# A change to a kernel

A Trainium2 kernel in Tile. Each change is traced through the code before it is run; then its result is given, and at the end why.

## The reference

~~~python
import jax, jax.numpy as jnp
from jax import lax
import numpy as np
D_MODEL = 1024
BATCH = 1
SEQ = 2048
DEPTH = 1
D_MIX = D_MODEL
HEAD_DIM = 64
D_CONV = D_MIX // 4
CONV_GROUPS = D_CONV // HEAD_DIM
D_SGU = D_MIX // 4
SGU_HEADS = D_SGU // HEAD_DIM
D_SB = D_MIX - D_CONV - D_SGU
SB_HEADS = D_SB // HEAD_DIM
D_IN = 2 * D_CONV + 2 * D_SGU + 3 * D_SB
CONV_K = 31
CHUNK = 128
Q_BLOCK = 128
FFN_CONV_K = 3
D_FF = ((8 * D_MODEL // 3 + 127) // 128) * 128
EPS = 1e-6
kernel_name = "hybrid_conv_sgu_stickbreak_block"
def _rms(x):
    xf = x.astype(jnp.float32)
    return xf * lax.rsqrt(jnp.mean(xf * xf, axis=-1, keepdims=True) + EPS)
def rmsnorm(x, g):
    return (_rms(x) * g.astype(jnp.float32)).astype(x.dtype)
def layernorm(x, g, b):
    xf = x.astype(jnp.float32)
    mu = jnp.mean(xf, axis=-1, keepdims=True)
    var = jnp.mean(jnp.square(xf - mu), axis=-1, keepdims=True)
    y = (xf - mu) * lax.rsqrt(var + EPS)
    return (y * g.astype(jnp.float32) + b.astype(jnp.float32)).astype(x.dtype)
def causal_dwconv(x, w, b):
    c = x.shape[-1]
    k = w.shape[0]
    y = lax.conv_general_dilated(
        x, w[:, None, :].astype(x.dtype), window_strides=(1,), padding=[(k - 1, 0)],
        dimension_numbers=("NWC", "WIO", "NWC"), feature_group_count=c)
    return y + b.astype(x.dtype)
def conformer_conv(a_val, a_gate, conv_w, conv_b, ln_g, ln_b):
    h = a_val * jax.nn.sigmoid(a_gate)
    h = causal_dwconv(h, conv_w, conv_b)
    h = layernorm(h, ln_g, ln_b)
    return jax.nn.silu(h)
def chunked_sgu(u, v, ln_g, ln_b, w_s, b_s):
    bsz, s, c = u.shape
    u = jax.nn.gelu(u, approximate=False)
    v = layernorm(jax.nn.gelu(v, approximate=False), ln_g, ln_b)
    v = v.reshape(bsz, s // CHUNK, CHUNK, SGU_HEADS, HEAD_DIM)
    mask = jnp.tril(jnp.ones((CHUNK, CHUNK), dtype=bool))
    ws = jnp.where(mask[None], w_s, 0.0).astype(v.dtype)
    mixed = jnp.einsum("hts,bnshd->bnthd", ws, v)
    mixed = mixed + b_s.T.astype(v.dtype)[None, None, :, :, None]
    return u * mixed.reshape(bsz, s, c)
def stick_breaking_attention(q, k, v):
    bsz, s, h, d = q.shape
    scale = d ** -0.5
    q = q.transpose(0, 2, 1, 3)
    k = k.transpose(0, 2, 1, 3)
    v = v.transpose(0, 2, 1, 3)
    outs = []
    for i in range(s // Q_BLOCK):
        q0 = i * Q_BLOCK
        n = q0 + Q_BLOCK
        qb = q[:, :, q0:n]
        kb = k[:, :, :n]
        vb = v[:, :, :n]
        z = jnp.einsum("bhqd,bhkd->bhqk", qb, kb).astype(jnp.float32) * scale
        t_pos = q0 + jnp.arange(Q_BLOCK)[:, None]
        s_pos = jnp.arange(n)[None, :]
        mask = s_pos < t_pos
        log_1m_beta = jnp.where(mask, -jax.nn.softplus(z), 0.0)
        log_beta = -jax.nn.softplus(-z)
        log_a = log_beta + lax.cumsum(log_1m_beta, axis=3, reverse=True) - log_1m_beta
        a = jnp.where(mask, jnp.exp(log_a), 0.0)
        outs.append(jnp.einsum("bhqk,bhkd->bhqd", a.astype(vb.dtype), vb))
    o = jnp.concatenate(outs, axis=2).transpose(0, 2, 1, 3)
    return o.reshape(bsz, s, h * d)
def setup_inputs(seed: int = 0) -> dict:
    key = jax.random.key(seed)
    ks = jax.random.split(key, 20)
    f32 = jnp.float32
    def nrm(k, shape, scale):
        return jax.random.normal(k, shape, f32) * scale
    return {
        "x": nrm(ks[0], (BATCH, SEQ, D_MODEL), 1.0),
        "g_mix": 1.0 + nrm(ks[1], (DEPTH, D_MODEL), 0.02),
        "w_in": nrm(ks[2], (DEPTH, D_MODEL, D_IN), D_MODEL ** -0.5),
        "conv_w": nrm(ks[3], (DEPTH, CONV_K, D_CONV), CONV_K ** -0.5),
        "conv_b": nrm(ks[4], (DEPTH, D_CONV), 0.02),
        "conv_ln_g": 1.0 + nrm(ks[5], (DEPTH, D_CONV), 0.02),
        "conv_ln_b": nrm(ks[6], (DEPTH, D_CONV), 0.02),
        "sgu_ln_g": 1.0 + nrm(ks[7], (DEPTH, D_SGU), 0.02),
        "sgu_ln_b": nrm(ks[8], (DEPTH, D_SGU), 0.02),
        "sgu_w": nrm(ks[9], (DEPTH, SGU_HEADS, CHUNK, CHUNK), 0.5 * CHUNK ** -0.5),
        "sgu_b": 1.0 + nrm(ks[10], (DEPTH, SGU_HEADS, CHUNK), 0.02),
        "g_out": 1.0 + nrm(ks[11], (DEPTH, D_MIX), 0.02),
        "w_out": nrm(ks[12], (DEPTH, D_MIX, D_MODEL), D_MIX ** -0.5),
        "g_ffn": 1.0 + nrm(ks[13], (DEPTH, D_MODEL), 0.02),
        "w_up": nrm(ks[14], (DEPTH, D_MODEL, 2 * D_FF), D_MODEL ** -0.5),
        "ffn_conv_w": nrm(ks[15], (DEPTH, FFN_CONV_K, 2 * D_FF), FFN_CONV_K ** -0.5),
        "ffn_conv_b": nrm(ks[16], (DEPTH, 2 * D_FF), 0.02),
        "w_down": nrm(ks[17], (DEPTH, D_FF, D_MODEL), D_FF ** -0.5),
        "g_final": 1.0 + nrm(ks[18], (D_MODEL,), 0.02),
    }
def reference(x, g_mix, w_in, conv_w, conv_b, conv_ln_g, conv_ln_b, sgu_ln_g, sgu_ln_b,
              sgu_w, sgu_b, g_out, w_out, g_ffn, w_up, ffn_conv_w, ffn_conv_b, w_down,
              g_final):
    bsz, s, _ = x.shape
    splits = np.cumsum([D_CONV, D_CONV, D_SGU, D_SGU, D_SB, D_SB]).tolist()
    for l in range(DEPTH):
        h = rmsnorm(x, g_mix[l])
        p = h @ w_in[l]
        a_val, a_gate, b_u, b_v, c_q, c_k, c_v = jnp.split(p, splits, axis=-1)
        y_a = conformer_conv(a_val, a_gate, conv_w[l], conv_b[l], conv_ln_g[l], conv_ln_b[l])
        y_b = chunked_sgu(b_u, b_v, sgu_ln_g[l], sgu_ln_b[l], sgu_w[l], sgu_b[l])
        hs = (bsz, s, SB_HEADS, HEAD_DIM)
        y_c = stick_breaking_attention(c_q.reshape(hs), c_k.reshape(hs), c_v.reshape(hs))
        y = jnp.concatenate([_rms(y_a), _rms(y_b), _rms(y_c)], axis=-1)
        y = (y * g_out[l].astype(jnp.float32)).astype(x.dtype)
        x = x + y @ w_out[l]
        h = rmsnorm(x, g_ffn[l])
        up = causal_dwconv(h @ w_up[l], ffn_conv_w[l], ffn_conv_b[l])
        gate, val = jnp.split(up, 2, axis=-1)
        x = x + (jax.nn.silu(gate) * val) @ w_down[l]
    return rmsnorm(x, g_final)
_first_inputs = setup_inputs
def setup_inputs(seed=0):
    import zlib
    import numpy as np
    out = dict(_first_inputs(seed))
    spreads = {}
    factors = {'g_mix': 2.998,
     'conv_b': 4.015,
     'conv_ln_g': 5.863,
     'conv_ln_b': 7.034,
     'sgu_ln_g': 8.0,
     'sgu_ln_b': 8.0,
     'sgu_b': 8.0,
     'g_out': 3.72,
     'g_ffn': 4.728,
     'ffn_conv_b': 4.954,
     'g_final': 2.903}
    for name, (base, spread) in spreads.items():
        noise = np.random.default_rng([zlib.crc32(name.encode()), seed]).standard_normal(out[name].shape)
        drawn = base * np.exp(spread * noise) if base else spread * noise
        out[name] = __import__('jax').numpy.asarray(drawn.astype(out[name].dtype))
    for name, factor in factors.items():
        out[name] = (out[name] * factor).astype(out[name].dtype)
    return out
_narrow_inputs = setup_inputs
def setup_inputs(seed=0):
    out = dict(_narrow_inputs(seed))
    wider = {'conv_ln_g': 4.39,
     'conv_ln_b': 3.75,
     'sgu_ln_g': 12.0,
     'sgu_ln_b': 12.0,
     'sgu_b': 5.39,
     'g_final': 3.26}
    for name, times in wider.items():
        mean = out[name].mean()
        out[name] = (mean + times * (out[name] - mean)).astype(out[name].dtype)
    return out
_drawn_inputs = setup_inputs
def setup_inputs(seed=0):
    import zlib
    import numpy as np
    out = dict(_drawn_inputs(seed))
    spreads = {}
    factors = {}
    for name, (base, spread) in spreads.items():
        noise = np.random.default_rng([zlib.crc32(name.encode()), seed]).standard_normal(out[name].shape)
        drawn = base * np.exp(spread * noise) if base else spread * noise
        out[name] = __import__('jax').numpy.asarray(drawn.astype(out[name].dtype))
    for name, factor in factors.items():
        out[name] = (out[name] * factor).astype(out[name].dtype)
    return out
~~~

## The kernel

This version passes the check below. Parts that the changes do not touch are left out, as marked.

~~~python
from contextlib import ExitStack
import concourse.bass as bass
import concourse.tile as tile
from concourse import mybir
from concourse.masks import make_identity
from concourse._compat import with_exitstack
F32 = mybir.dt.float32
F32R = mybir.dt.float32r
AF = mybir.ActivationFunctionType
ALU = mybir.AluOpType
PSUM = bass.MemoryType.PSUM
DRAM = bass.MemoryType.DRAM
P = 128
EPS = 1e-6
NEG = -1.0e30
# ... lines 16 to 39 left out
):
    nc = tc.nc
    V, G, A, T = nc.vector, nc.gpsimd, nc.scalar, nc.tensor
    S, D = x.shape[1], x.shape[2]
    KD = D // P
    HALF = S // 2
    NTH = HALF // P
    CONV_K = conv_w.shape[1]
    HALO = CONV_K - 1
    D_FF = w_down.shape[1]
    NF = D_FF // P
    NPAIR = 4
    NKB = S // P
    NQ = S // 512
    KH = KD // 2
    xt = x[0].rearrange("(n p) d -> n p d", p=P)
# ... lines 56 to 58 left out
    w_out_r = w_out[0].rearrange("(k p) c -> k p c", p=P)
    w_down_r = w_down[0].rearrange("(k p) c -> k p c", p=P)
    cpool = ctx.enter_context(tc.tile_pool(name="cpool", bufs=1))
    dpool = ctx.enter_context(tc.tile_pool(name="dpool", bufs=1, space=DRAM))
    qh_d = dpool.tile([NPAIR, P, S], F32R, tag="qh_d", name="qh_d")
    ql_d = dpool.tile([NPAIR, P, S], F32R, tag="ql_d", name="ql_d")
# ... lines 65 to 128 stand in the diff
    convb_c = vec1[:, 24:26]
    convw_c = vec1[:, 26:88]
    sgub_c = vec1[:, 88:92]
    def rstd(dst, ms, tmp):
        V.tensor_scalar(tmp, ms, EPS, None, op0=ALU.add)
        G.tensor_tensor(dst, tmp, mhalf[:, : ms.shape[-1]], op=ALU.pow)
    def mm3(ps, lh, ll, rh, rl, start, stop):
        T.matmul(ps, lh, rh, start=start, stop=False)
        T.matmul(ps, lh, rl, start=False, stop=False)
        T.matmul(ps, ll, rh, start=False, stop=stop)
    def split_pool(hi, lo, src):
        A.copy(hi, src)
        G.tensor_tensor(lo, src, hi, op=ALU.subtract)
    cl, cr = ExitStack(), ExitStack()
    def pool(stack, name, bufs, side="left", space=None):
        kw = {"space": space} if space is not None else {}
        return stack.enter_context(tc.tile_pool(name=name, bufs=bufs, side=side, **kw))
    gp = pool(cl, "gp", 1)
    ep = pool(cl, "ep", 2)
    bp = pool(cl, "bp", 4)
    sp = pool(cl, "sp", 4)
# ... lines 150 to 164 stand in the diff
        wsr = bp.tile([P, 4, P], F32, tag="b4", name="wsr")
        nc.sync.dma_start(wsr, sgu_w[0].rearrange("h t s -> t h s"))
        wsm = bp.tile([P, 4, P], F32, tag="b4", name="wsm")
        for h in range(4):
            G.affine_select(
# ... lines 170 to 176 stand in the diff
        V.tensor_tensor(
            wst_l.rearrange("p h t -> p (h t)"), pt,
            wst_h.rearrange("p h t -> p (h t)"), op=ALU.subtract,
        )
    def load_x(hf, ch):
        hs = []
        for j in range(4):
            xi = xp.tile([P, D], F32, tag="xi", name="xi")
            nc.sync.dma_start(xi, xt[hf * NTH + ch * 4 + j])
            hs.append(xi)
        return hs
    def norm_x(hs):
        for xi in hs:
            junk = bp.tile([P, D], F32, tag="b4", name="junk")
            ms = sp.tile([P, 1], F32, tag="ms", name="ms")
            A.activation(junk, xi, AF.Square, scale=1.0 / 32.0, accum_out=ms)
            tm = sp.tile([P, 1], F32, tag="tm", name="tm")
# ... lines 194 to 197 left out
        hi = hp.tile([P, KD, 512], F32R, tag="hTh", name="hTh")
        lo = hp.tile([P, KD, 512], F32R, tag="hTl", name="hTl")
        for k in range(KD):
            pt = tp.tile([P, 512], F32, tag="tp", name="ptn")
# ... lines 202 to 223 left out
        ps = pj.tile([P, 512], F32, tag="pj", name="pjt")
        cs = slice(ct * P, (ct + 1) * P)
# ... lines 226 to 232 left out
        ps = pj.tile([P, 512], F32, tag="pj", name="pjd")
        ts_ = slice(jj * P, (jj + 1) * P)
# ... lines 235 to 244 left out
            st = sp.tile([P, 6], F32, tag="st", name="st")
            V.bn_stats(st, src[:, j, :])
            V.bn_aggr(mv[:, j, :], st)
        tm = sp.tile([P, 4], F32, tag="tm4", name="tm4")
# ... lines 249 to 261 left out
    def branch_rms(y):
        ms = sp.tile([P, 4], F32, tag="ms4", name="ms4")
        for j in range(4):
            jk = bp.tile([P, 256], F32, tag="jk", name="jk", bufs=1)
            A.activation(
                jk, y[:, j, :], AF.Square, scale=1.0 / 16.0, accum_out=ms[:, j : j + 1]
            )
        tm = sp.tile([P, 4], F32, tag="tm4", name="tm4b")
        rs = sp.tile([P, 4], F32, tag="rs4", name="rs4b")
        rstd(rs, ms, tm)
        for j in range(4):
# ... lines 273 to 279 stand in the diff
                )
            row = row0 + t
            yh = ep.tile([P, 512], F32R, tag="eh", name="yh")
            yl = ep.tile([P, 512], F32R, tag="el", name="yl")
            A.mul(yh, pt, gout_c[:, row : row + 1])
            V.scalar_tensor_tensor(
                yl, pt, gout_c[:, row : row + 1], yh, op0=ALU.mult, op1=ALU.subtract
            )
            dma32(yh_d[row, :, tok0 : tok0 + 512], yh)
            dma32(yl_d[row, :, tok0 : tok0 + 512], yl)
    def conv_steps(cvs):
        for t in range(2):
# ... lines 292 to 298 left out
            for kk in range(1, CONV_K):
                V.scalar_tensor_tensor(
                    cv, glu[:, t, kk : kk + HALF],
                    convw_c[:, 2 * kk + t : 2 * kk + t + 1], cv,
                    op0=ALU.mult, op1=ALU.add,
                )
                yield
    def advance(gen, n):
        for _ in range(n):
            next(gen, None)
# ... lines 309 to 315 stand in the diff
                    T.transpose(
                        pt[:, jj, t * P : (t + 1) * P], cvs[t][:, j * P : (j + 1) * P],
                        ident,
                    )
            A.copy(xc[:, 2 * j2 : 2 * j2 + 2, :], pt)
        ya = bp.tile([P, 4, 256], F32, tag="b4", name="ya")
        layernorm(ya, xc, clng, clnb)
# ... lines 323 to 329 stand in the diff
        vh = bp.tile([P, 4, 4, 64], F32R, tag="b4", name="vh")
        vl = bp.tile([P, 4, 4, 64], F32R, tag="b4", name="vl")
        vnv = vn.rearrange("p n (h d) -> p h n d", h=4)
        split_pool(vh, vl, vnv)
        return vh, vl
    def branch_b_tail(uv, vh, vl, hf, q4):
        pm = mp.tile([P, 4, 4, 64], F32, tag="mp", name="pm")
        for h in range(4):
            mm3(pm[:, h], wst_h[:, h, :], wst_l[:, h, :], vh[:, h], vl[:, h], True, True)
        yb = bp.tile([P, 4, 256], F32, tag="b4", name="yb")
        for h in range(4):
            hs_ = slice(h * 64, (h + 1) * 64)
            V.scalar_tensor_tensor(
                yb[:, :, hs_], pm[:, h], sgub_c[:, h : h + 1], uv[:, :, hs_],
# ... lines 344 to 358 stand in the diff
                pg = proj_t(w, 2 + t, hT[ch])
                sg = ep.tile([P, 512], F32, tag="sg", name="sg", bufs=1)
                A.activation(sg, pg, AF.Sigmoid)
                pv = proj_t(w, t, hT[ch])
                V.tensor_tensor(
# ... lines 364 to 371 stand in the diff
        uvs = []
        for q4 in range(2):
            uv = bp.tile([P, 4, 512], F32, tag="uv", name="uv", bufs=2)
            for j in range(4):
# ... lines 376 to 381 stand in the diff
            for ct in range(NPAIR):
                for ch in range(2):
                    ps = proj_t(w, ct, hT[ch])
                    eh = ep.tile([P, 512], F32R, tag="eh", name="eh")
                    el = ep.tile([P, 512], F32R, tag="el", name="el")
                    A.copy(eh, ps)
                    V.tensor_tensor(el, ps, eh, op=ALU.subtract)
# ... lines 389 to 400 stand in the diff
            if hf == 0 and j == 2:
                xs = load_x(1, 0)
                norm_x(xs)
            if hf == 0 and j == 4:
                nxt.append(transpose_x(xs))
                xs = load_x(1, 1)
                norm_x(xs)
            ps = proj_d(w, hT[j // 4], j % 4)
            vt = ep.tile([P, NPAIR, 4, 64], F32R, tag="vt", name="vt", bufs=2)
            psv = ps.rearrange("p (a b d) -> p a b d", a=NPAIR, b=2)
            A.copy(vt[:, :, 0:4:3, :], psv)
            for b in range(2):
                V.tensor_tensor(
                    vt[:, :, 1 + b, :], psv[:, :, b, :], vt[:, :, 3 * b, :],
# ... lines 415 to 426 stand in the diff
    ap_ = pool(cr, "ap", 1, "right")
    tp2 = pool(cr, "tp2", 3, "right")
    zp = pool(cr, "zp", 2, "right", space=PSUM)
    atp = pool(cr, "atp", 2, "right", space=PSUM)
# ... lines 431 to 437 stand in the diff
    otp = pool(cl, "otp", 2, space=PSUM)
    gffn_b = wo.tile([P, D], F32, tag="gffn_b", name="gffn_b")
    wo_h, wo_l = [], []
    def load_wo(f):
        raw = xo.tile([P, D], F32, tag="xo", name="rawo")
        nc.sync.dma_start(raw, w_out_r[f])
# ... lines 444 to 448 left out
    def store_blocks(n, he, ho):
        dst = hc_d[n // NTH, :, (n % NTH) // 2]
        b11, b21 = he[:, 0:512], he[:, 512:1024]
        b12, b22 = ho[:, 0:512], ho[:, 512:1024]
        nc.sync.dma_start(dst[0], b11)
        nc.sync.dma_start(dst[1], b21)
        nc.sync.dma_start(dst[2], b22)
        t3 = xo.tile([P, 512], F32, tag="t3", name="t3", bufs=1)
        G.tensor_tensor(t3, b22, b12, op=ALU.subtract)
        G.tensor_tensor(b12, b12, b11, op=ALU.subtract)
        G.tensor_tensor(b22, b22, b12, op=ALU.subtract)
        G.tensor_tensor(b21, b21, b22, op=ALU.subtract)
        nc.sync.dma_start(dst[3], b22)
# ... lines 462 to 519 stand in the diff
        qB = kv.tile([P, 512], F32R, tag="qB", name="qB")
        dma32(qA[0:64], qh_d[pr, 0:64, t_s])
        dma32(qA[64:128], ql_d[pr, 0:64, t_s])
        dma32(qB[0:64], ql_d[pr, 64:128, t_s])
        dma32(qB[64:128], qh_d[pr, 64:128, t_s])
        return qA, qB
# ... lines 526 to 550 left out
    def front(p, kc, hd, j):
        if kc not in p.kv:
            p.kv[kc] = load_kv(kc, p.pr)
        kt, kL = p.kv[kc][hd], p.kv[kc][2]
        qt = p.q[hd]
        diag = kc == p.qs
        hr = slice(64 * hd, 64 * hd + 64)
# ... lines 558 to 564 stand in the diff
        om = ap_.tile([P, 513], F32, tag="om", name="om", bufs=10)
        be = ap_.tile([P, 512], F32, tag="be", name="be", bufs=10)
        A.activation(om[:, :w_], pz[:, :w_], AF.Sigmoid, scale=-0.125)
        A.activation(be[:, :w_], pz[:, :w_], AF.Sigmoid, scale=0.125)
        if diag:
            V.memset(om[:, w_ : w_ + 1], 1.0)
# ... lines 571 to 581 left out
    def transpose_a(p, kc, hd, b, a4):
        j0 = b if kc == p.qs else 0
        c_ = slice(j0 * P, 512)
        pt = atp.tile([P, 512], F32, tag="atp", name="pat")
# ... lines 586 to 594 left out
    def times_v(p, kc, hd, b, ah, al, c_):
# ... lines 596 to 599 left out
        first = kc == p.qs and b == 0
        T.matmul(po[:, c_], vb, ah[:, c_], start=first, stop=False)
        T.matmul(po[:, c_], vb, al[:, c_], start=False, stop=kc == 0 and b == 3)
    def finish_pair(p, sq):
        pr = p.pr
        yp = tp2.tile([P, 512], F32, tag="tmp", name="yp", bufs=2)
        tmp = tp2.tile([P, 512], F32, tag="tmp", name="tmp", bufs=2)
        for hd in range(2):
            hr = slice(64 * hd, 64 * hd + 64)
            other = slice(64 * (1 - hd), 64 * (1 - hd) + 64)
            A.copy(tmp[hr], p.po[hd][other])
            V.tensor_tensor(yp[hr], p.po[hd][hr], tmp[hr], op=ALU.add)
        ych = yc.tile([P, 512], F32R, tag="ych", name="ych")
        ycl = yc.tile([P, 512], F32R, tag="ycl", name="ycl")
# ... lines 614 to 625 stand in the diff
            T.matmul(
                pq[:, j : j + 1], sq[:, j * P : (j + 1) * P], ones, start=True, stop=True
            )
        rc = yb_.tile([P, 4], F32, tag="rc", name="rc")
        rct = yb_.tile([P, 4], F32, tag="rct", name="rct")
        V.tensor_scalar(rct, pq[:, :4], 1.0 / 512.0, EPS, op0=ALU.mult, op1=ALU.add)
        G.tensor_tensor(rc, rct, mhalf[:, :4], op=ALU.pow)
        return rc
    units = [
        (qs, pr, kc, hd)
        for qs in range(NQ)
        for pr in range(NPAIR)
        for kc in range(qs, -1, -1)
# ... lines 639 to 650 stand in the diff
            qs, pr, kc, hd = units[u]
            if (qs, pr) not in pairs:
                pairs[qs, pr] = Pair(qs, pr)
            a4s.setdefault(u, []).append(front(pairs[qs, pr], kc, hd, j))
            if s_ == 0:
# ... lines 656 to 661 stand in the diff
            parts_t[u, b] = transpose_a(pairs[qs, pr], kc, hd, b, a4s[u])
        if 0 <= s_ - LAG_V < 4 * NU:
            u, b = divmod(s_ - LAG_V, 4)
            qs, pr, kc, hd = units[u]
            p = pairs[qs, pr]
            times_v(p, kc, hd, b, *parts_t.pop((u, b)))
# ... lines 668 to 685 stand in the diff
    wu = pool(cr, "wu", 8, "right")
    r3 = pool(cr, "r3", 2, "right")
    sm = pool(cr, "sm", 6, "right")
    s3 = pool(cr, "s3", 2, "right")
    halo = s3.tile([P, 2 * NF, 2], F32, tag="halo", name="halo", bufs=1)
    def small(dt=F32, nm="sm"):
        return sm.tile([P, 512], dt, tag="sm", name=nm)
    def raw_tile(i):
        return r3.tile([P, D], F32, tag=f"raw{i}", name=f"raw{i}")
    def v4(t):
        return t.rearrange("p (k c) -> p k c", k=4)
    def w_parts(src, nm):
        hi = wu.tile([P, KH, P], F32R, tag="wuh", name=f"wh{nm}")
        lo = wu.tile([P, KH, P], F32R, tag="wul", name=f"wl{nm}")
        split_pool(hi, lo, src)
        return hi, lo
    def up_weights(f):
        raw = []
        for s_ in range(2):
            r_ = raw_tile(s_).rearrange("p (k c) -> p k c", k=KD)
            c0 = s_ * D_FF + f * P
# ... lines 707 to 711 left out
        V.tensor_tensor(s1, a21, a22, op=ALU.add)
        V.tensor_tensor(s2, s1, a11, op=ALU.subtract)
        yield w_parts(a11, "11")
        yield w_parts(a12, "12")
        V.tensor_tensor(a12, a12, s2, op=ALU.subtract)
        yield w_parts(a12, "4")
        yield w_parts(s2, "2")
        V.tensor_tensor(a11, a11, a21, op=ALU.subtract)
# ... lines 720 to 725 stand in the diff
    cl.close()
    cl = ExitStack()
    th = pool(cl, "th", 56)
    wk = pool(cl, "wk", 8)
    ups = pool(cl, "ups", 8, space=PSUM)
    def bank(nm):
# ... lines 732 to 744 stand in the diff
                for j in range(4):
                    T.transpose(
                        pt[:, j * P : (j + 1) * P], st[j][:, k * P : (k + 1) * P], ident
                    )
                hi, lo = t_tile("thh"), t_tile("thl")
                A.copy(hi, pt)
                V.tensor_tensor(lo, pt, hi, op=ALU.subtract)
                parts.append((hi, lo))
            yield parts
    def add(dst, ps, other):
        V.tensor_tensor(dst, ps, other, op=ALU.add)
# ... lines 756 to 758 left out
    def up_quad(hf, f, parts, blocks, hook):
        us = []
        for s_ in range(2):
            u = wk.tile([P, 2 + HALF], F32, tag="wk", name=f"u{s_}")
# ... lines 763 to 791 left out
        for s_ in range(2):
# ... lines 793 to 795 left out
            t_ = wk.tile([P, 2 + HALF], F32, tag="wk", name=f"t{s_}")[:, :HALF]
# ... lines 797 to 806 left out
        V.tensor_tensor(gv[1], gv[0], gv[1], op=ALU.mult)
        return gv[1]
    PRODUCTS = [
        (0, "11", ((0, 0), (0, 1), (1, 0), (1, 1))),
        (1, "21", ((0, 0),)),
        (6, "22", ((0, 1),)),
        (5, "3", ((1, 0), (1, 1))),
        (3, "1", ((0, 1), (1, 1))),
# ... lines 815 to 856 stand in the diff
            if t_ is not None:
                dst.append(t_)
    def act_parts(hf, sb, m):
# ... lines 860 to 866 stand in the diff
                    "f p t -> p f t"
                ),
            )
            hi = wu.tile([P, KH, P], F32R, tag="wuh", name="sah")[:, :n, :]
            lo = wu.tile([P, KH, P], F32R, tag="wul", name="sal")[:, :n, :]
            A.copy(hi, ar)
# ... lines 873 to 879 stand in the diff
            if i >= len(hblk):
                take(hgen, hblk, i + 1 - len(hblk))
            return hblk[i]
        d_gen, d_w = down_weights(PRODUCTS[0][1]), []
        order = [r_ * NFH + f for f in range(NFH) for r_ in range(2)]
        e = None
        for qi, f in enumerate(order):
            nxt = []
# ... lines 888 to 899 left out
            f0 = f - NFH
# ... lines 901 to 903 left out
            d_ = wk.tile([P, 2 + HALF], F32, tag="wk", name="d_")
# ... lines 905 to 917 left out
            a_ = wk.tile([P, 2 + HALF], F32, tag="wk", name="acc")[:, :D]
# ... lines 919 to 957 left out
                ms = s3.tile([P, 2], F32, tag="ms", name="msf")
# ... lines 959 to 963 left out
                tm = s3.tile([P, 1], F32, tag="tm", name="tmf")
# ... lines 965 to 981 left out
def kernel(**inputs):
# ... lines 983 to 989 left out
    for name in _INS:
        a = _np.ascontiguousarray(inputs[name])
        arrays[f"in_{name}_dram"] = a
        args.append(
            nc.dram_tensor(
                f"in_{name}_dram", a.shape, _mybir.dt.from_np(a.dtype), kind="ExternalInput"
            ).ap()
        )
# ... lines 998 to 1004 stand in the diff
    return got[0]
~~~

## The check

Each version is built for the chip and then run in the instruction-level simulator with its race detector on. The run must end, and the outputs must be finite and agree with the reference within bounds. A version can fail by a data race, a semaphore race, a deadlock, NaN or inf, wrong values, a read of memory that it has not written, or a refusal by the build. The simulator fills memory that was never written with NaN and refuses most reads of bytes that still belong to an earlier tile. Tile gives a tile its slot at its first write; tiles of one tag take their slots in the order in which the code first writes them, while other ready work may be reordered; a deadlock over slots is found when the kernel is built. The race detector takes semaphore waits and drains, with what follows from them, as order. Queue order serves between TensorE's matmuls and transposes, except in the row-tile case below; on another engine it does not order a compute instruction's write after an earlier compute instruction's read, whatever the distance. It also counts as data races, when nothing orders them, two engines on one PSUM bank and 32-partition quadrant, reads included; two matmuls from different row tiles of one tiling mode into one bank and quadrant; and two Pool instructions in which different Q7 cores both read or both write the same 16 partitions, the cores being counted from each operand's start partition. A wait on an engine's compute instruction covers its earlier compute instructions. Most reads of SBUF or PSUM bytes last written under another tensor's name are refused, padding included.

## Change 1, to the kernel above

~~~diff
--- before.py
+++ after.py
@@ -65,64 +65,22 @@
     kh_d = dpool.tile([NPAIR, P, S], F32R, tag="kh_d", name="kh_d")
     kl_d = dpool.tile([NPAIR, P, S], F32R, tag="kl_d", name="kl_d")
     v_d = dpool.tile([NKB, P, NPAIR * 256], F32R, tag="v_d", name="v_d")
-    yh_d = dpool.tile([4, P, S], F32R, tag="yh_d", name="yh_d")
-    yl_d = dpool.tile([4, P, S], F32R, tag="yl_d", name="yl_d")
+    yh_d = dpool.tile([8, P, S], F32R, tag="yh_d", name="yh_d")
+    yl_d = dpool.tile([8, P, S], F32R, tag="yl_d", name="yl_d")
     x1_d = dpool.tile([NKB, P, D], F32, tag="x1_d", name="x1_d")
     NFH = NF // 2
     s_d = dpool.tile([2, 7, NFH, P, 512], F32, tag="s_d", name="s_d")
+    wd_d = dpool.tile([4, P, NFH, 512], F32, tag="wd_d", name="wd_d")
     hc_d = dpool.tile([2, 7, 4, P, 512], F32, tag="hc_d", name="hc_d")
     def dma32(dst, src):
         nc.sync.dma_start(dst.bitcast(F32), src.bitcast(F32))
     ident = cpool.tile([P, P], F32, tag="ident", name="ident")
-    make_identity(nc, ident)
     ident_r = cpool.tile([P, P], F32R, tag="ident_r", name="ident_r")
-    V.tensor_copy(ident_r, ident)
     mask_r = cpool.tile([P, P], F32R, tag="mask_r", name="mask_r")
     mhalf = cpool.tile([P, 16], F32, tag="mhalf", name="mhalf")
-    V.memset(mhalf, -0.5)
     ones = cpool.tile([P, 1], F32, tag="ones", name="ones")
-    V.memset(ones, 1.0)
     vec1 = cpool.tile([P, 92], F32, tag="vec1", name="vec1")
     vec2 = cpool.tile([P, 176], F32, tag="vec2", name="vec2")
-    rffn = cpool.tile([P, NKB], F32, tag="rffn", name="rffn")
-    with tc.tile_pool(name="ini", bufs=1) as ini, tc.tile_pool(
-        name="inips", bufs=2, space=PSUM
-    ) as inips:
-        mf = ini.tile([P, P], F32, tag="mf", name="mf")
-        V.memset(mf, NEG)
-        m2 = ini.tile([P, P], F32, tag="m2", name="m2")
-        G.affine_select(
-            out=m2, in_=mf, pattern=[[1, P]], compare_op=ALU.is_ge,
-            fill=0.0, base=0, channel_multiplier=-1,
-        )
-        V.tensor_copy(mask_r, m2)
-        r1 = ini.tile([92, P], F32, tag="r1", name="r1")
-        for row, src in (
-            (0, g_mix), (8, g_ffn), (16, g_out), (24, conv_b),
-        ):
-            n = src.shape[1] // P
-            nc.sync.dma_start(r1[row : row + n], src[0].rearrange("(k p) -> k p", p=P))
-        nc.sync.dma_start(r1[26:88], conv_w[0].rearrange("k (t p) -> (k t) p", p=P))
-        nc.sync.dma_start(r1[88:92], sgu_b[0])
-        pt = inips.tile([P, 512], F32, tag="ip", name="pt1")
-        T.transpose(pt[:, :92], r1, ident[:92, :92])
-        V.tensor_copy(vec1, pt[:, :92])
-        for h in range(2):
-            r2 = ini.tile([88, P], F32, tag="r2", name=f"r2_{h}")
-            if h == 0:
-                nc.sync.dma_start(
-                    r2, ffn_conv_w[0, 0:2].rearrange("j (c p) -> (j c) p", p=P)
-                )
-            else:
-                nc.sync.dma_start(
-                    r2[:44], ffn_conv_w[0, 2].rearrange("(c p) -> c p", p=P)
-                )
-                nc.sync.dma_start(
-                    r2[44:88], ffn_conv_b[0].rearrange("(c p) -> c p", p=P)
-                )
-            pt = inips.tile([P, 512], F32, tag="ip", name=f"pt2_{h}")
-            T.transpose(pt[:, :88], r2, ident[:88, :88])
-            V.tensor_copy(vec2[:, 88 * h : 88 * h + 88], pt[:, :88])
     gmix_c = vec1[:, 0:8]
     gffn_c = vec1[:, 8:16]
     gout_c = vec1[:, 16:24]
@@ -150,15 +108,55 @@
     xp = pool(cl, "xp", 4)
     tp = pool(cl, "tp", 2, space=PSUM)
     mp = pool(cl, "mp", 1, space=PSUM)
+    bt = pool(cr, "bt", 1, "right", space=PSUM)
     hp = pool(cr, "hp", 2, "right")
     wp = pool(cr, "wp", 5, "right")
     rp = pool(cr, "rp", 2, "right")
-    pj = pool(cr, "pj", 4, "right", space=PSUM)
+    pj = pool(cr, "pj", 3, "right", space=PSUM)
     wst_h = gp.tile([P, 4, P], F32R, tag="wst_h", name="wst_h")
     wst_l = gp.tile([P, 4, P], F32R, tag="wst_l", name="wst_l")
     glu = gp.tile([P, 2, HALO + HALF], F32, tag="glu", name="glu")
     lnc = [gp.tile([P, 256], F32, tag=f"ln{n}", name=f"ln{n}") for n in range(4)]
     clng, clnb, slng, slnb = lnc
+    def constants():
+        make_identity(nc, ident)
+        V.tensor_copy(ident_r, ident)
+        V.memset(mhalf, -0.5)
+        V.memset(ones, 1.0)
+        mf = bp.tile([P, P], F32, tag="b4", name="mf")
+        V.memset(mf, NEG)
+        m2 = bp.tile([P, P], F32, tag="b4", name="m2")
+        G.affine_select(
+            out=m2, in_=mf, pattern=[[1, P]], compare_op=ALU.is_ge,
+            fill=0.0, base=0, channel_multiplier=-1,
+        )
+        V.tensor_copy(mask_r, m2)
+        r1 = bp.tile([92, P], F32, tag="b4", name="r1")
+        for row, src in ((0, g_mix), (8, g_ffn), (16, g_out), (24, conv_b)):
+            n = src.shape[1] // P
+            nc.sync.dma_start(r1[row : row + n], src[0].rearrange("(k p) -> k p", p=P))
+        nc.sync.dma_start(r1[26:88], conv_w[0].rearrange("k (t p) -> (k t) p", p=P))
+        nc.sync.dma_start(r1[88:92], sgu_b[0])
+        pt = bt.tile([P, 512], F32, tag="bt", name="pt1")
+        T.transpose(pt[:, :92], r1, ident[:92, :92])
+        V.tensor_copy(vec1, pt[:, :92])
+    def ffn_constants():
+        for h in range(2):
+            r_ = bp.tile([88, P], F32, tag="b4", name="r_")
+            if h == 0:
+                nc.sync.dma_start(
+                    r_, ffn_conv_w[0, 0:2].rearrange("j (c p) -> (j c) p", p=P)
+                )
+            else:
+                nc.sync.dma_start(
+                    r_[:44], ffn_conv_w[0, 2].rearrange("(c p) -> c p", p=P)
+                )
+                nc.sync.dma_start(
+                    r_[44:88], ffn_conv_b[0].rearrange("(c p) -> c p", p=P)
+                )
+            pt = bt.tile([P, 512], F32, tag="bt", name="pt2")
+            T.transpose(pt[:, :88], r_, ident[:88, :88])
+            V.tensor_copy(vec2[:, 88 * h : 88 * h + 88], pt[:, :88])
     def branch_constants():
         for t_, src in zip(lnc, (conv_ln_g, conv_ln_b, sgu_ln_g, sgu_ln_b)):
             nc.sync.dma_start(t_, src[0].partition_broadcast(P))
@@ -170,7 +168,7 @@
                 out=wsm[:, h, :], in_=wsr[:, h, :], pattern=[[-1, P]],
                 compare_op=ALU.is_ge, fill=0.0, base=0, channel_multiplier=1,
             )
-        pt = tp.tile([P, 512], F32, tag="tp", name="ptw")
+        pt = bt.tile([P, 512], F32, tag="bt", name="ptw")
         for h in range(4):
             T.transpose(pt[:, h * P : (h + 1) * P], wsm[:, h, :], ident)
         A.copy(wst_h.rearrange("p h t -> p (h t)"), pt)
@@ -273,7 +271,7 @@
             V.tensor_scalar(y[:, j, :], y[:, j, :], rs[:, j : j + 1], None, op0=ALU.mult)
     def store_t(src, row0, tok0):
         for t in range(2):
-            pt = tp.tile([P, 512], F32, tag="tp", name="pst")
+            pt = bt.tile([P, 512], F32, tag="bt", name="pst")
             for j in range(4):
                 T.transpose(
                     pt[:, j * P : (j + 1) * P], src[:, j, t * P : (t + 1) * P], ident
@@ -309,7 +307,7 @@
     def branch_a_tail(cvs, hf, q4):
         xc = bp.tile([P, 4, 256], F32, tag="b4", name="xc")
         for j2 in range(2):
-            pt = tp.tile([P, 2, 256], F32, tag="tp", name="pta")
+            pt = bt.tile([P, 2, 256], F32, tag="bt", name="pta")
             for jj in range(2):
                 j = q4 * 4 + j2 * 2 + jj
                 for t in range(2):
@@ -323,7 +321,7 @@
         A.activation(xc, ya, AF.Sigmoid)
         G.tensor_tensor(ya, ya, xc, op=ALU.mult)
         branch_rms(ya)
-        store_t(ya, 0, hf * HALF + q4 * 512)
+        return lambda: store_t(ya, 0, hf * HALF + q4 * 512)
     def branch_b_norm(uv):
         vn = uv[:, :, 256:512]
         layernorm(vn, vn, slng, slnb)
@@ -344,15 +342,43 @@
                 op0=ALU.add, op1=ALU.mult,
             )
         branch_rms(yb)
-        store_t(yb, 2, hf * HALF + q4 * 512)
+        return lambda: store_t(yb, 2, hf * HALF + q4 * 512)
+    def down_blocks():
+        for f in range(NFH):
+            r0 = xp.tile([P, D], F32, tag="xi", name="wd0")
+            r1 = xp.tile([P, D], F32, tag="xi", name="wd1")
+            nc.sync.dma_start(r0, w_down_r[f])
+            nc.sync.dma_start(r1, w_down_r[NFH + f])
+            b11, b12, b21, b22 = r0[:, 0:512], r0[:, 512:D], r1[:, 0:512], r1[:, 512:D]
+            t3 = xp.tile([P, D], F32, tag="xi", name="wd3")[:, 0:512]
+            G.tensor_tensor(t3, b22, b12, op=ALU.subtract)
+            G.tensor_tensor(b12, b12, b11, op=ALU.subtract)
+            G.tensor_tensor(b22, b22, b12, op=ALU.subtract)
+            G.tensor_tensor(b21, b21, b22, op=ALU.subtract)
+            for i, t_ in enumerate((b12, b22, t3, b21)):
+                nc.sync.dma_start(wd_d[i, :, f, :], t_)
+            yield
+    xs = load_x(0, 0)
+    constants()
     V.memset(glu[:, :, 0:HALO], 0.0)
-    xs = load_x(0, 0)
     norm_x(xs)
     hT = [transpose_x(xs)]
     w = load_w(0)
     xs = load_x(0, 1)
     norm_x(xs)
     hT.append(transpose_x(xs))
+    wd_gen = down_blocks()
+    later = []
+    def after(n, fn):
+        later.append([n, fn])
+    def tick():
+        for e in list(later):
+            e[0] -= 1
+            if e[0] <= 0:
+                later.remove(e)
+                e[1]()
+    def put_off_store(fn, n):
+        after(n, fn)
     for hf in range(2):
         for ch in range(2):
             for t in range(2):
@@ -364,8 +390,10 @@
                     glu[:, t, HALO + ch * 512 : HALO + (ch + 1) * 512], pv, sg,
                     op=ALU.mult,
                 )
+                tick()
         if hf == 0:
             branch_constants()
+            ffn_constants()
         cvs = []
         conv = conv_steps(cvs)
         w = load_w(512)
@@ -376,6 +404,7 @@
                 ps = proj_d(w, hT[q4], j)
                 A.activation(uv[:, j, :], ps, AF.Gelu)
                 advance(conv, 2)
+                tick()
             uvs.append((uv, *branch_b_norm(uv)))
         for c0, hd, ld in ((1536, kh_d, kl_d), (1024, qh_d, ql_d)):
             w = load_w(c0)
@@ -389,12 +418,12 @@
                     t0 = hf * HALF + ch * 512
                     dma32(hd[ct, :, t0 : t0 + 512], eh)
                     dma32(ld[ct, :, t0 : t0 + 512], el)
-                    advance(conv, 3)
+                    advance(conv, 2 if c0 == 1536 else 3)
+                    if hf == 0 and ch == 1:
+                        advance(wd_gen, 2 if ct < 2 else 1)
+                    tick()
                     if c0 == 1536 and ct in (0, 2) and ch == 1:
-                        branch_b_tail(*uvs[ct // 2], hf, ct // 2)
-        advance(conv, 62)
-        if hf == 0:
-            V.tensor_copy(glu[:, :, 0:HALO], glu[:, :, HALF : HALF + HALO])
+                        after(3, branch_b_tail(*uvs[ct // 2], hf, ct // 2))
         w = load_w(2048)
         nxt = []
         for j in range(NTH):
@@ -415,12 +444,20 @@
                     op=ALU.subtract,
                 )
             dma32(v_d[hf * NTH + j], vt.rearrange("p a b d -> p (a b d)"))
-            if j in (2, 5):
-                branch_a_tail(cvs, hf, j // 4)
+            advance(conv, 2)
+            tick()
+            if j == 3:
+                advance(conv, 62)
+                if hf == 0:
+                    V.tensor_copy(glu[:, :, 0:HALO], glu[:, :, HALF : HALF + HALO])
+            if j in (3, 6):
+                after(3, branch_a_tail(cvs, hf, j // 4))
         if hf == 0:
             w = load_w(0)
             nxt.append(transpose_x(xs))
             hT = nxt
+    while later:
+        tick()
     cr.close()
     cr = ExitStack()
     kv = pool(cr, "kv", 2, "right")
@@ -431,7 +468,7 @@
     cl.close()
     cl = ExitStack()
     wo = pool(cl, "wo", 1)
-    yc = pool(cl, "yc", 6)
+    yc = pool(cl, "yc", 2)
     yb_ = pool(cl, "yb_", 2)
     xo = pool(cl, "xo", 2)
     opp = pool(cl, "opp", 2, space=PSUM)
@@ -462,58 +499,58 @@
         nc.sync.dma_start(dst[4], t3)
         nc.sync.dma_start(dst[5], b12)
         nc.sync.dma_start(dst[6], b21)
-    def out_proj(qs, ycs, rc):
+    def out_loads(n):
+        ts_ = slice(n * P, (n + 1) * P)
+        x1 = xo.tile([P, D], F32, tag="xo", name="x1")
+        nc.sync.dma_start(x1, xt[n])
+        t = []
+        for src, tag in ((yh_d, "yh"), (yl_d, "yl")):
+            y = yb_.tile([P, 8, P], F32R, tag=tag, name=tag)
+            for f in (0, 4):
+                dma32(y[:, f : f + 4], src[f : f + 4, :, ts_].rearrange("f p t -> p f t"))
+            t.append(y)
+        return x1, *t
+    def out_proj(qs, rc):
         even = None
+        nxt = out_loads(qs * 4)
         for j in range(4):
             n = qs * 4 + j
-            x1 = xo.tile([P, D], F32, tag="xo", name="x1")
-            nc.sync.dma_start(x1, xt[n])
-            yh = yb_.tile([P, 4, P], F32R, tag="yabh", name="yabh")
-            yl = yb_.tile([P, 4, P], F32R, tag="yabl", name="yabl")
-            ts_ = slice(n * P, (n + 1) * P)
-            dma32(yh, yh_d[:, :, ts_].rearrange("f p t -> p f t"))
-            dma32(yl, yl_d[:, :, ts_].rearrange("f p t -> p f t"))
-            js = slice(j * P, (j + 1) * P)
+            x1, yh, yl = nxt
             for nh in range(2):
                 cs = slice(nh * 512, (nh + 1) * 512)
-                ps = opp.tile([P, 512], F32, tag="opp", name="pab")
-                for f in range(4):
-                    mm3(
-                        ps, yh[:, f, :], yl[:, f, :], wo_h[f][:, cs], wo_l[f][:, cs],
-                        f == 0, f == 3,
-                    )
-                    if f < 3:
-                        yield
-                V.tensor_tensor(x1[:, cs], ps, x1[:, cs], op=ALU.add)
-                yield
-                ps = opp.tile([P, 512], F32, tag="opp", name="pc")
-                for f in range(4):
-                    mm3(
-                        ps, ycs[f][0][:, js], ycs[f][1][:, js],
-                        wo_h[4 + f][:, cs], wo_l[4 + f][:, cs], f == 0, f == 3,
-                    )
-                    if f < 3:
-                        yield
-                V.scalar_tensor_tensor(
-                    x1[:, cs], ps, rc[:, j : j + 1], x1[:, cs],
-                    op0=ALU.mult, op1=ALU.add,
-                )
-                if nh == 1:
-                    nc.sync.dma_start(x1_d[n], x1)
-                    h = xo.tile([P, D], F32, tag="h", name="h")
-                    ms = yb_.tile([P, 1], F32, tag="ms", name="ms2")
-                    A.activation(h, x1, AF.Square, scale=1.0 / 32.0, accum_out=ms)
-                    tm = yb_.tile([P, 1], F32, tag="tm", name="tm2")
-                    r = yb_.tile([P, 1], F32, tag="r", name="r_ffn")
-                    rstd(r, ms, tm)
-                    V.scalar_tensor_tensor(
-                        h, x1, r, gffn_b, op0=ALU.mult, op1=ALU.mult
-                    )
-                    if j % 2 == 0:
-                        even = h
+                if nh == 1 and j < 3:
+                    nxt = out_loads(n + 1)
+                for g in range(2):
+                    ps = opp.tile([P, 512], F32, tag="opp", name="pab")
+                    for f in range(4 * g, 4 * g + 4):
+                        mm3(
+                            ps, yh[:, f, :], yl[:, f, :], wo_h[f][:, cs], wo_l[f][:, cs],
+                            f % 4 == 0, f % 4 == 3,
+                        )
+                        if f % 4 < 3:
+                            yield
+                    if g == 0:
+                        V.tensor_tensor(x1[:, cs], ps, x1[:, cs], op=ALU.add)
                     else:
-                        store_blocks(n, even, h)
-                yield
+                        V.scalar_tensor_tensor(
+                            x1[:, cs], ps, rc[:, j : j + 1], x1[:, cs],
+                            op0=ALU.mult, op1=ALU.add,
+                        )
+                    if nh == 1 and g == 1:
+                        nc.sync.dma_start(x1_d[n], x1)
+                        h = xo.tile([P, D], F32, tag="h", name="h")
+                        ms = yb_.tile([P, 1], F32, tag="ms", name="ms2")
+                        A.activation(h, x1, AF.Square, scale=1.0 / 32.0, accum_out=ms)
+                        tm = yb_.tile([P, 1], F32, tag="tm", name="tm2")
+                        r = yb_.tile([P, 1], F32, tag="r", name="r_ffn")
+                        rstd(r, ms, tm)
+                        G.tensor_scalar(h, x1, r, 1.0, op0=ALU.mult, op1=ALU.mult)
+                        G.tensor_tensor(h, h, gffn_b, op=ALU.mult)
+                        if j % 2 == 0:
+                            even = h
+                        else:
+                            store_blocks(n, even, h)
+                    yield
     def load_q(qs, pr):
         t_s = slice(qs * 512, (qs + 1) * 512)
         qA = kv.tile([P, 512], F32R, tag="qA", name="qA")
@@ -558,7 +595,9 @@
         w_ = P * (j + 1) if diag else 512
         j_s = slice(j * P, (j + 1) * P)
         pz = zp.tile([P, 512], F32, tag="zp", name="pz")
-        T.matmul(pz[:, :w_], qt[:, j_s], kt[:, :w_], start=True, stop=False)
+        anchor[0] = T.matmul(
+            pz[:, :w_], qt[:, j_s], kt[:, :w_], start=True, stop=False
+        )
         T.matmul(pz[:, :w_], qt[hr, j_s], kL[hr, :w_], start=False, stop=not diag)
         if diag:
             T.matmul(pz[:, w_ - P : w_], ident_r, mask_r, start=False, stop=True)
@@ -614,12 +653,14 @@
         gc = gout_c[:, 4 + pr : 5 + pr]
         A.mul(ych, yp, gc)
         V.scalar_tensor_tensor(ycl, yp, gc, ych, op0=ALU.mult, op1=ALU.subtract)
+        t_s = slice(p.qs * 512, (p.qs + 1) * 512)
+        dma32(yh_d[4 + pr, :, t_s], ych)
+        dma32(yl_d[4 + pr, :, t_s], ycl)
         if pr == 0:
             A.square(sq, yp)
         else:
             A.square(tmp, yp)
             V.tensor_tensor(sq, sq, tmp, op=ALU.add)
-        return ych, ycl
     def rms_c(sq):
         pq = opp.tile([P, 512], F32, tag="opp", name="pq")
         for j in range(4):
@@ -639,12 +680,14 @@
         for hd in range(2)
     ]
     pairs = {}
-    ycs, sqs = {}, {}
+    anchor = [None]
+    sqs = {}
     filler = iter(())
     debt = 0.0
     LAG_T, LAG_V = 7, 9
     NU = len(units)
     a4s, parts_t = {}, {}
+    start_fill = None
     for s_ in range(4 * NU + LAG_V):
         if s_ < 4 * NU:
             u, j = divmod(s_, 4)
@@ -656,6 +699,16 @@
                 nc.sync.dma_start(gffn_b, g_ffn[0].partition_broadcast(P))
             if s_ < 24 and s_ % 3 == 0:
                 load_wo(s_ // 3)
+        if s_ == start_fill:
+            q_done = max(sqs)
+            filler = out_proj(q_done, rms_c(sqs[q_done]))
+        qs = units[min(s_ // 4, NU - 1)][0]
+        if s_ < 4 * NU:
+            debt += 1.08 * 64.0 / (32 * (qs + 1))
+        while debt >= 1.0:
+            with tc.issue_after(anchor[0].ins):
+                next(filler, None)
+            debt -= 1.0
         if 0 <= s_ - LAG_T < 4 * NU:
             u, b = divmod(s_ - LAG_T, 4)
             qs, pr, kc, hd = units[u]
@@ -668,18 +721,12 @@
             if kc == 0 and hd == 1 and b == 3:
                 if pr == 0:
                     sqs[qs] = yb_.tile([P, 512], F32, tag="sq", name="sq", bufs=1)
-                    ycs[qs] = []
-                ycs[qs].append(finish_pair(p, sqs[qs]))
+                finish_pair(p, sqs[qs])
                 if pr == NPAIR - 1:
                     for _ in filler:
                         pass
-                    filler = out_proj(qs, ycs[qs], rms_c(sqs[qs]))
-        qs = units[min(s_ // 4, NU - 1)][0]
-        if s_ < 4 * NU:
-            debt += 1.4 * 64.0 / (32 * (qs + 1))
-        while debt >= 1.0:
-            next(filler, None)
-            debt -= 1.0
+                    filler = iter(())
+                    start_fill = s_ + 3 if s_ < 4 * NU else s_
     last = filler
     cr.close()
     cr = ExitStack()
@@ -720,6 +767,20 @@
         yield w_parts(a11, "3")
         yield w_parts(s1, "1")
         yield w_parts(a22, "22")
+    def stage_h(hf, b, narrow):
+        if narrow:
+            st = [small(nm="hst") for _ in range(4)]
+            for j in range(4):
+                nc.sync.dma_start(st[j], hc_d[hf, b, j])
+            return st
+        st = []
+        for j in (0, 2):
+            t_ = wk.tile([P, 2 + HALF], F32, tag="wk", name="hst2")[:, :HALF]
+            t_ = t_.rearrange("p (j c) -> p j c", j=2)
+            nc.sync.dma_start(t_, hc_d[hf, b, j : j + 2].rearrange("j p c -> p j c"))
+            st += [t_[:, 0, :], t_[:, 1, :]]
+        return st
+    first_block = stage_h(0, 0, True)
     up_parts = list(up_weights(0))
     for _ in last:
         pass
@@ -732,13 +793,12 @@
         return ups.tile([P, 512], F32, tag="ups", name=nm)
     def t_tile(nm):
         return th.tile([P, 512], F32R, tag="t", name=nm)
-    def h_blocks(hf):
+    def h_blocks(hf, first=None):
+        staged = [first] if first else []
         for b in range(7):
-            st = []
-            for j in range(4):
-                t_ = small(nm="hst")
-                nc.sync.dma_start(t_, hc_d[hf, b, j])
-                st.append(t_)
+            while len(staged) < min(7, b + (3 if hf == 0 else 1)):
+                staged.append(stage_h(hf, len(staged), hf == 1))
+            st = staged[b]
             parts = []
             for k in range(KH):
                 pt = bank("pth")
@@ -815,42 +875,23 @@
         (4, "2", ((0, 1), (1, 0), (1, 1))),
         (2, "4", ((1, 0),)),
     ]
+    DIRECT = {"11": (0, 0), "21": (NFH, 0), "22": (NFH, 512)}
+    COMBINED = {"1": 0, "2": 1, "3": 2, "4": 3}
     def down_weights(tb):
-        for f in range(NFH):
-            lo_, hi_ = slice(0, 512), slice(512, 1024)
-            need = {
-                "11": (lo_, None), "21": (None, lo_), "22": (None, hi_),
-                "3": (hi_, hi_), "1": (slice(0, 1024), None),
-                "2": (slice(0, 1024), hi_), "4": (slice(0, 1024), slice(0, 1024)),
-            }[tb]
-            t = []
-            for r_ in range(2):
-                if need[r_] is None:
-                    t.append(None)
-                    continue
-                t_ = raw_tile(r_)
-                nc.sync.dma_start(t_[:, need[r_]], w_down_r[r_ * NFH + f, :, need[r_]])
-                t.append(t_)
-            def sub(dst, a, b):
-                V.tensor_tensor(dst, a, b, op=ALU.subtract)
-                return dst
-            if tb == "11":
-                src = t[0][:, lo_]
-            elif tb == "21":
-                src = t[1][:, lo_]
-            elif tb == "22":
-                src = t[1][:, hi_]
-            elif tb == "3":
-                src = sub(t[1][:, hi_], t[1][:, hi_], t[0][:, hi_])
+        for f0 in range(0, NFH, 2):
+            n = min(2, NFH - f0)
+            t_ = raw_tile(f0 // 2 % 2).rearrange("p (f c) -> p f c", f=2)[:, :n, :]
+            if tb in DIRECT:
+                r_, c0 = DIRECT[tb]
+                src = w_down_r[r_ + f0 : r_ + f0 + n, :, c0 : c0 + 512]
+                src = src.rearrange("f p c -> p f c")
             else:
-                src = sub(t[0][:, hi_], t[0][:, hi_], t[0][:, lo_])
-                if tb != "1":
-                    src = sub(t[1][:, hi_], t[1][:, hi_], src)
-                if tb == "4":
-                    src = sub(t[1][:, lo_], t[1][:, lo_], src)
-            hi, lo = t_tile("dwh"), t_tile("dwl")
-            split_pool(hi, lo, src)
-            yield hi, lo
+                src = wd_d[COMBINED[tb], :, f0 : f0 + n, :]
+            nc.sync.dma_start(t_, src)
+            for i in range(n):
+                hi, lo = t_tile("dwh"), t_tile("dwl")
+                split_pool(hi, lo, t_[:, i, :])
+                yield hi, lo
     def take(gen, dst, n):
         for _ in range(n):
             t_ = next(gen, None)
@@ -860,7 +901,7 @@
         parts = []
         for f0 in (0, 4, 8):
             n = min(4, NFH - f0)
-            ar = v4(small(nm="ar"))[:, :n, :]
+            ar = v4(th.tile([P, 512], F32, tag="t", name="ar"))[:, :n, :]
             nc.sync.dma_start(
                 ar,
                 s_d[hf, sb, f0 : f0 + n, :, m * P : (m + 1) * P].rearrange(
@@ -873,7 +914,7 @@
             V.tensor_tensor(lo, ar, hi, op=ALU.subtract)
             parts += [(hi[:, i, :], lo[:, i, :]) for i in range(n)]
         return parts
-    hgen = h_blocks(0)
+    hgen = h_blocks(0, first_block)
     hblk = []
     for hf in range(2):
         def blocks(i):
@@ -998,7 +1039,7 @@
     for i, (shape, dtype) in enumerate(_OUTS):
         dt = _mybir.dt.from_np(_np.dtype(dtype))
         args.append(nc.dram_tensor(f"out_{i}_dram", shape, dt, kind="ExternalOutput").ap())
-    with _tile.TileContext(nc) as tc:
+    with _tile.TileContext(nc, schedule_with_timeline_sim=True) as tc:
         kernel_body(tc, *args)
     r = _run(nc, [arrays], core_ids=[0])
     got = tuple(r.results[0][f"out_{i}_dram"] for i in range(len(_OUTS)))
~~~

### Trace

**Step 1, the hunks in order.**
- `yh_d`, `yl_d` grow from 4 to 8 rows. `wd_d` [4, P, NFH, 512] is new. The `ini`/`inips` pools go.
- `bt` (1 PSUM bank, right) is added and `pj` drops from 4 to 3. `constants` and `ffn_constants` use tags `b4` and `bt`.
- `ptw`, `pst`, `pta` move from `tp` to `bt`.
- The tails return a lambda holding `store_t`. `down_blocks` uses tag `xi` and writes `wd_d`. `after`/`tick` defer the stores.
- The conv advances are spread differently, and the tails move from j 2 and 5 to j 3 and 6.
- `yc` goes from 6 to 2 buffers.
- `out_proj` reads all 8 rows from DRAM, prefetches by `out_loads`, and puts two Pool operations on `h`.
- `front` records `anchor`. `finish_pair` writes `yh_d[4 + pr]`.
- The filler start moves to a test on `start_fill`, and the filler pump moves up inside the loop.
- `stage_h` and `first_block` are new, and `h_blocks` stages ahead in `wk`.
- `down_weights` reads `wd_d`. `ar` takes tag `t`. The timeline-sim scheduling flag is set.

**Step 2, PSUM in phase one.** `tp` takes 2 banks. `pm` is 4·4·64·4 = 4096 bytes, so `mp` takes 2. `bt` takes 1 and `pj` takes 3. The sum is 8, the number of banks. The stores that use `bt` must run before `cr.close()`; `while later: tick()` stands just before it.

**Step 3, constants.** Is anything read before it is written? `load_x(0, 0)` only issues DMAs. `constants()` then writes `ident`, `mhalf`, `ones`, `mask_r` and `vec1` before `norm_x`. Rows 0–7, 8–15, 16–23, 24–25, 26–87 and 88–91 fill all 92 rows of `r1`. For `vec2`, h=0 fills 2·44 = 88 rows and h=1 fills 44+44. Complete.

**Step 4, slots of `b4` (4).** After both norms `vh0, vl0, vh1, vl1` fill the tag. `branch_b_tail` for q4=0 emits its matmuls, the last shown readers of `vh0, vl0`, and then writes `yb`, so a slot can free. Its store runs after the ticks at (ct1,ch0), (ct1,ch1) and (ct2,ch0), before the second tail at (ct2,ch1). At j=3 `ya` is held until the tick at j=6, while the junk tiles of j=4 rotate through the other slots. The second `ya` is held past j=7 into the next half's second tick. No cycle appears in the printed lines.

**Step 5, conv.** The advances are 8·2 = 16, then 8·2 = 16, then 8·3 = 24, then 2 for each of j=0..3 = 8, which covers all 2·31 = 62 steps, so `advance(conv, 62)` finds nothing left to drain. The halo copy and the first tail follow it in the same j=3 trip. `cvs` is complete there.

**Step 6, `down_blocks`.** NF = 22, so NFH = 11. The advances per c0 are 2+2+1+1 = 6, hence 12 in total, covering 11 blocks. The stored order is b12−b11, b22−(b12−b11), b22−b12, b21−(b22−(b12−b11)). `COMBINED` maps "1":0, "2":1, "3":2, "4":3, equal to the removed formulas. `xi` needs three tiles per trip against four slots, and each trip's tiles are freed by its own DMAs.

**Step 7, `out_proj` body.** For f in 0..3 and 4..7, `f % 4` gives start at 0 and 4 and stop at 3 and 7. `x1`, `yh`, `yl` each have the current and the next tile live in two slots. The Pool operations touch SBUF only, so the ban on PSUM is kept. `ych` goes to row 4+pr, which pairs with `wo_h[4 + pr]`. `issue_after(anchor[0].ins)` refers to a matmul traced in the same iteration, because debt only grows for s_ < 4·NU. The edge points backwards in program order.

**Step 8, when `out_proj` starts.** NU = 8·(1+2+3+4) = 80, so the loop is `range(329)`, s_ = 0..328. The order inside a trip is: `front`, then `if s_ == start_fill`, then the pump, then transposes, then `times_v` and `finish_pair`.
- First trips: qs=0 has 8 units, steps 0..31. The last is handled at s_ = 31+9 = 40, which sets `start_fill = 43`. At s_ = 43 the test is met and the filler for qs 0 begins. `sq` has one slot; the next `sq` comes at qs=1, pr=0, later than 43.
- Middle: qs=1 ends at unit 23, step 95, handled at s_ = 104, with start 107. qs=2 ends at unit 47, step 191, handled at s_ = 200, with start 203. Both are met.
- Last: unit 79, b=3 is step 319, handled at s_ = 328. `units[79]` is (3, 3, 0, 1), so `pr == NPAIR - 1`. The old filler is drained, `filler = iter(())`, and since 328 ≥ 320, `start_fill = s_` = 328.

**Step 9, is 328 ever tested again?** The test for trip 328 stood earlier in that same trip, when `start_fill` was still 203. The range ends at 328. The hunk goes straight from the assignment to `last = filler`, with `cr.close()` next. So `last` is the empty iterator, and the later `for _ in last: pass` does nothing. In the removed code `filler = out_proj(qs, ycs[qs], rms_c(sqs[qs]))` was assigned at this point, so `last` carried it. Now no `out_proj(3, …)` is made.

**Step 10, what is missing.** `out_proj(3)` is the only shown writer of `x1_d[12..15]` and, through `store_blocks(13, …)` and `store_blocks(15, …)`, of `hc_d[1, :, 2]` and `hc_d[1, :, 3]` (n // 8 = 1; (n % 8)//2 = 2 and 3). `hc_d` as a tile is otherwise written, so its allocation is no obstacle. In the second half `stage_h(1, b, True)` issues `nc.sync.dma_start(st[j], hc_d[hf, b, j])` for j = 0..3. Trips j = 2 and 3 read DRAM that nobody wrote. These tiles feed the transposes, the up products and the output.

**Step 11, remaining places.** In `h_blocks(0)`, blocks b..b+2 are staged: at b=1 three blocks of two `wk` tiles, 6 of 8, plus two `u` tiles, which is 8; block 1 is freed by its own transposes. Part of `up_quad` is left out, so this is not settled further. `ar` shares `t` with 56 slots; the deciding prefetch lines are left out. `down_weights` takes `n = 1` at f0 = 10, and both views stay in range. None of these gives a printed failure.

**Step 12, weighing.** The missing last `out_proj` is certain on every schedule, since it is settled while the Python is traced. The first symptom is expected at the load of `hc_d[1, 0, 2]`: a read of never-written memory, which the NaN fill could also cause to be reported as NaN. The slot questions in step 11 are only possible. The forecast is a failure by the unwritten read.

Verdict before the run: it reads memory that it has not written, or goes out of bounds (chance of passing: 4 in 100).

### Result

The version produced NaN or inf.

~~~text
NonfiniteError: hc_d_70 has 65536 nan elements, 100%
~~~

## Trying a fix

Steps 9 and 10 found it. The message's 65536 elements of `hc_d_70` are 128 × 512, one block, as in an unwritten `hc_d[1, 0, 2]`. A repair must build `out_proj` for `qs` 3 after `range(329)` and hand it to `last`; the `last = filler` line does both.

~~~diff
--- before.py
+++ after.py
@@ -728,5 +728,5 @@
                     filler = iter(())
                     start_fill = s_ + 3 if s_ < 4 * NU else s_
-    last = filler
+    last = out_proj(NQ - 1, rms_c(sqs[NQ - 1]))
     cr.close()
     cr = ExitStack()
~~~

The loop has finished the last pair, so `sq` is complete; `rms_c` runs before `cr.close()`, and the generator is drained before `cl.close()`. It uses only left pools and `cpool`, and writes rows 12 to 15 and the missing `hc_d` blocks. Its prefetch keeps two tiles per tag in two slots, as in earlier calls. The main risk is a fault in the second half that the NaN hid. Chance of passing: 77 in 100.

The patched version passed the check.

The run confirms that supplying the last projection clears the reported NaN and lets every later stage pass; the patched version was not run on a chip. It cures the fault and gives up no hunk. The `else s_` branch of `start_fill` remains and could go, since nothing tests its value. The forecast's "uses only left pools and `cpool`" omits `dpool`, which holds `yh_d`, `yl_d`, `x1_d` and `hc_d`. Its "A repair must build `out_proj` for `qs` 3 after `range(329)`" is too strict: the last trip could also assign `out_proj(...)` to `filler` right after `finish_pair`, as the removed code did, and `last = filler` would carry it. No hunk was tested alone.

## Why change 1 failed

Work that starts at a test on the loop counter needs a trip in which that test follows the assignment. Here the test comes earlier in the trip, and the last assignment falls in the last trip. The removed code assigned `out_proj(...)` to `filler` directly in the block that finished the pair, so `last` always carried the real generator.

The code settles that a chip would be harmed (not run): `x1_d[12..15]` and the two missing `hc_d` block indices would hold whatever DRAM held.

The trace in hindsight. The cause was right, but the kind of report named first was not. Steps 8 and 9 decided it: in trip 328 the test precedes the assignment, so `last` is empty. Step 10 holds.

Step 12 is false in "The forecast is a failure by the unwritten read": the check reported NaN, the alternative that the step ranked second.

Step 11 rested on left-out lines for `wk` and for the `t` slots, and step 4 judged `b4` by the printed lines alone. The patched version passes with those lines unchanged, which settles these doubts for the simulator.

To carry over. When the start of deferred work moves into a test on the loop counter, run the last trip by hand: check that the value set there is still tested afterwards, or that what the code after the loop takes over is the real work rather than an empty iterator.
